# A change to a kernel

A Trainium2 kernel in raw Bass. Each change is traced through the code before it is run; then its result is given, and at the end why.

## The inputs

From the reference program:

~~~python
D_MODEL = 1024
BATCH = 1
SEQ = 256
DEPTH = 2
DEC_BATCH = 8
DEC_SEQ = 1
PAST_LEN = 2048
PAGE_SIZE = 128
N_MIXERS = 2
N_RET_LAYERS = (DEPTH + 1) // 2
N_GLA_LAYERS = DEPTH // 2
RET_HEADS = 4
RET_DK = D_MODEL // RET_HEADS
RET_DV = 2 * RET_DK
RET_CHUNK = 64
ROPE_BASE = 10000.0
GLA_HEADS = 4
GLA_DK = D_MODEL // (2 * GLA_HEADS)
GLA_DV = D_MODEL // GLA_HEADS
GLA_RANK = 16
GLA_TAU = 16.0
GLA_CHUNK = 16
N_EXPERTS = 64
TOP_K = 8
N_GROUPS = 8
TOPK_GROUPS = 4
D_EXPERT = D_MODEL // 4
D_SHARED = D_EXPERT
ROUTED_SCALE = 2.5
MOE_BLOCK = 128
EPS = 1e-6
kernel_name = "hybrid_retnet_gla_moe_adaln_step"
_drawn_inputs = setup_inputs
def setup_inputs(seed: int = 0) -> dict:
    key = jax.random.key(seed)
    ks = iter(jax.random.split(key, 40))
    def nrm(shape, scale):
        return jax.random.normal(next(ks), shape, jnp.float32) * scale
    def gain(shape):
        return 1.0 + nrm(shape, 0.02)
    D = D_MODEL
    ret_w = 2 * RET_HEADS * RET_DK + 2 * RET_HEADS * RET_DV
    gla_w = 2 * GLA_HEADS * GLA_DK + 2 * GLA_HEADS * GLA_DV
    return {
        "x_prompt": nrm((BATCH, SEQ, D), 1.0),
        "x_sample": nrm((DEC_BATCH, DEC_SEQ, D), 1.0),
        "state_ret": nrm((N_RET_LAYERS, DEC_BATCH, RET_HEADS, RET_DK, RET_DV), 0.1),
        "state_gla": nrm((N_GLA_LAYERS, DEC_BATCH, GLA_HEADS, GLA_DK, GLA_DV), 0.1),
        "c_prompt": nrm((BATCH, D), 1.0),
        "c_sample": nrm((DEC_BATCH, D), 1.0),
        "ret_w_in": nrm((N_RET_LAYERS, D, ret_w), D ** -0.5),
        "ret_norm_g": gain((N_RET_LAYERS, RET_HEADS * RET_DV)),
        "ret_w_out": nrm((N_RET_LAYERS, RET_HEADS * RET_DV, D), (RET_HEADS * RET_DV) ** -0.5),
        "gla_w_in": nrm((N_GLA_LAYERS, D, gla_w), D ** -0.5),
        "gla_w_a1": nrm((N_GLA_LAYERS, D, GLA_RANK), D ** -0.5),
        "gla_w_a2": nrm((N_GLA_LAYERS, GLA_RANK, GLA_HEADS * GLA_DK), GLA_RANK ** -0.5),
        "gla_b_a": nrm((N_GLA_LAYERS, GLA_HEADS * GLA_DK), 0.1),
        "gla_norm_g": gain((N_GLA_LAYERS, GLA_HEADS * GLA_DV)),
        "gla_w_out": nrm((N_GLA_LAYERS, GLA_HEADS * GLA_DV, D), (GLA_HEADS * GLA_DV) ** -0.5),
        "ada_w": nrm((DEPTH, D, 6 * D), 0.5 * D ** -0.5),
        "ada_b": nrm((DEPTH, 6 * D), 0.02),
        "norm_mix_g": gain((DEPTH, D)),
        "norm_ffn_g": gain((DEPTH, D)),
        "moe_w_router": nrm((DEPTH, D, N_EXPERTS), D ** -0.5),
        "moe_router_bias": nrm((DEPTH, N_EXPERTS), 0.01),
        "moe_w_gate": nrm((DEPTH, N_EXPERTS, D, D_EXPERT), D ** -0.5),
        "moe_w_up": nrm((DEPTH, N_EXPERTS, D, D_EXPERT), D ** -0.5),
        "moe_w_down": nrm((DEPTH, N_EXPERTS, D_EXPERT, D), D_EXPERT ** -0.5),
        "sh_w_gate": nrm((DEPTH, D, D_SHARED), D ** -0.5),
        "sh_w_up": nrm((DEPTH, D, D_SHARED), D ** -0.5),
        "sh_w_down": nrm((DEPTH, D_SHARED, D), D_SHARED ** -0.5),
        "final_norm_g": gain((D,)),
    }
def setup_inputs(seed=0):
    import zlib
    import numpy as np
    out = dict(_drawn_inputs(seed))
    spreads = {}
    factors = {'ret_norm_g': 2.702, 'gla_norm_g': 5.946, 'final_norm_g': 3.088}
    for name, (base, spread) in spreads.items():
        noise = np.random.default_rng([zlib.crc32(name.encode()), seed]).standard_normal(out[name].shape)
        drawn = base * np.exp(spread * noise) if base else spread * noise
        out[name] = __import__('jax').numpy.asarray(drawn.astype(out[name].dtype))
    for name, factor in factors.items():
        out[name] = (out[name] * factor).astype(out[name].dtype)
    return out
~~~

## The kernel

This version passes the check below. Parts that the changes do not touch are left out, as marked.

~~~python
import concourse.bass as bass
import numpy as np
from concourse import mybir
from contextlib import ExitStack
F32 = mybir.dt.float32
BF16 = mybir.dt.bfloat16
I32 = mybir.dt.int32
ALU = mybir.AluOpType
ACT = mybir.ActivationFunctionType
AX = mybir.AxisListType
P = 128
D = 1024
# ... lines 13 to 21 left out
GH, GDK, GDV = 4, 128, 256
# ... lines 23 to 25 left out
DE = D // 4
FC = DE // P
# ... lines 28 to 30 left out
XPAIRS = (XB + 1) // 2
# ... lines 32 to 80 left out
class Chain:
    def __init__(self, sem):
        self.sem, self.n = sem, 0
    def link(self, eng, ins):
        self.n += 1
        ins.then_inc(self.sem, 1)
        eng.wait_ge(self.sem, self.n)
class Core:
    pass
def build(nc, inp, out):
    ctx = ExitStack()
    with ctx:
# ... lines 93 to 102 left out
        k.gathered = [[nc.alloc_semaphore(name=f"moe{layer}_{n}") for n in ("rows_gathered", "extra_rows_gathered")]
# ... lines 104 to 106 left out
        k.sem = lambda name: k.mine.append(nc.alloc_semaphore(name=name)) or k.mine[-1]
# ... lines 108 to 137 left out
        for n, (what, _) in enumerate(k.plan):
# ... lines 139 to 190 left out
FIRST = 2
# ... lines 192 to 212 left out
def setup(k):
    nc, inp = k.nc, k.inp
    s_tab, s_in, s_cond = k.sem("tables_loaded"), k.sem("inputs_loaded"), k.sem("cond_loaded")
    s_silu, s_tr, s_cp = k.sem("cond_silu"), k.sem("inputs_transposed"), k.sem("transposed_copied")
# ... lines 217 to 221 left out
    with nc.Block() as block:
        @block.sync
        def _(sp):
# ... lines 225 to 231 left out
            for name, rows in (("ada_b", 96), ("norm_mix_g", 16), ("norm_ffn_g", 16), ("ret_norm_g", 16),
# ... lines 233 to 236 left out
                sp.dma_start(vn[at % P:at % P + rows, at // P, :], src).then_inc(s_in, 16)
                at += rows
# ... lines 239 to 244 left out
        def _(pe):
# ... lines 246 to 252 left out
            for t, rows in ((0, 128), (1, 36)):
                mm = nc.tensor.transpose(k.ps[:, 1, t * P:t * P + rows], vn[0:rows, t, :], k.ident[0:rows, 0:rows])
# ... lines 255 to 268 left out
            nc.vector.tensor_copy(k.before16[:, :], k.const("before"))
# ... lines 270 to 286 left out
def cond_transpose(k, out, rows):
    for m in range(2):
        mm = k.nc.tensor.transpose(out[:, m * P:(m + 1) * P], rows[:, m * P:(m + 1) * P], k.ident)
    return mm
def cond_store(k, layer, group, src):
    mod = k.mod[:, layer].rearrange("p g c s -> p (g c) s")
    bias = k.ada_b[:, layer].rearrange("p g c -> p (g c)")
    to = bass.ds(group * 8, 8)
    src = src[:, 0:256].rearrange("p (m j s) -> p j m s", m=2, j=4)[:, :, :, 0:NCOND]
    return k.nc.vector.tensor_tensor(mod[:, to, :].rearrange("p (j m) s -> p j m s", m=2), src,
                                     bias[:, to].rearrange("p (j m) -> p j m", m=2).unsqueeze(3)
# ... lines 298 to 301 left out
def conditioning(k):
    nc = k.nc
    s_row, s_tr, s_out = (k.sem(f"mod_{n}") for n in ("rows_out", "transposed", "out"))
    rows = k.scratch[:, 6000:6000 + FIRST * 256].rearrange("p (g n) -> p g n", g=FIRST)
    groups = [k.places["ada"][4 * g:4 * g + 4] for g in range(FIRST)]
    with nc.Block() as block:
# ... lines 308 to 311 left out
        def _(pe):
# ... lines 313 to 316 left out
            for g in range(FIRST):
                pe.wait_ge(s_row, g + 1)
                cond_transpose(k, k.ps[:, 4 + g], rows[:, g]).then_inc(s_tr, 1)
        @block.scalar
        def _(act):
            for g in range(FIRST):
                for n in groups[g]:
                    wait_used(k, act, n)
                nc.scalar.copy(rows[:, g], k.ps[:, g, 0:256]).then_inc(s_row, 1)
# ... lines 326 to 332 left out
class Norm:
    def __init__(self, k, layer, which, sq, tmp, root):
# ... lines 335 to 337 left out
        self.s_sq, self.s_sum, self.s_ms, self.s_rt, self.s_prod, self.s_h, self.s_samples = (
            k.sem(f"norm{tag}_{n}") for n in ("squared", "summed", "meansq", "root", "scaled", "chunk", "samples"))
# ... lines 340 to 381 left out
def norm(k, layer, which, fetch=None, old=()):
# ... lines 383 to 388 left out
    s_new = k.sem(f"norm{layer}{which}_experts_added")
# ... lines 390 to 433 left out
def retention(k):
# ... lines 435 to 437 left out
    def area(cols):
        at[0] += cols
        assert at[0] <= k.size
        return sc[:, at[0] - cols:at[0]]
# ... lines 442 to 463 left out
    s_rot, s_vc = k.sem("ret_rotated"), k.sem("ret_values_copied")
    s_row, s_crt, s_mod = k.sem("mod_later_rows_out"), k.sem("mod_later_transposed"), k.sem("mod_later_out")
    loads = k.places["ret_in"]
    groups = [k.places["ada"][4 * g:4 * g + 4] for g in range(FIRST, DEPTH * 6)]
    with nc.Block() as block:
# ... lines 469 to 499 left out
        def _(v):
            for t in range(16):
# ... lines 502 to 511 left out
                for j, (a, b) in enumerate(((x1, cos), (x2, sin), (x1, sin), (x2, cos))):
                    ins = nc.vector.scalar_tensor_tensor(tmp[:, j], a, scale, b, ALU.mult, ALU.mult)
                ins.then_inc(s_rot, 1)
# ... lines 515 to 521 left out
        def _(act):
            for t in range(16):
                if t >= 8:
                    wait_used(k, act, loads[t])
                    for m in range(2):
                        ins = nc.scalar.copy(vo[:, 2 * (t - 8) + m], k.ps[:, 2 * (t % 2) + m, 0:T])
                    ins.then_inc(s_vc, 1)
                if t in AFTER:
# ... lines 530 to 534 left out
                    nc.scalar.copy(cond_rows[:, g % 2], k.ps[:, 4 + g % 2, 0:256]).then_inc(s_row, 1)
    tr, trs, s_at, s_o, s_st = (k.sem(f"ret_{n}") for n in ("tokens_first", "keys_first", "scores", "heads", "state"))
    c_v, c_k, c_at, c_o, c_st = (k.sem(f"ret_{n}") for n in (
        "values_out", "keys_out", "scores_out", "heads_out", "state_out"))
    s_v3 = k.sem("ret_sample_values_split")
    c_out = k.stored["ret_state_stored"]
    with nc.Block() as block:
# ... lines 542 to 592 left out
        def _(act):
            for h in range(RH):
# ... lines 595 to 597 left out
                for j in range(2):
                    nc.scalar.copy(vn[:, h % 2, j, :], k.ps[:, j, :])
                nc.scalar.copy(vs[0:COPIES, h * RDV:(h + 1) * RDV], k.ps[0:COPIES, 3, :]).then_inc(c_v, 1)
                act.wait_ge(s_o, h + 1)
                for c in range(2):
                    ins = nc.scalar.copy(vo[:, 4 * h + 2 * c:4 * h + 2 * c + 2, 0:TP],
                                         k.ps[:, 5 + c, :].rearrange("p (c t) -> p c t", c=2))
                ins.then_inc(c_o, 1)
        @block.vector
        def _(v):
# ... lines 608 to 610 left out
            for h in range(RH):
# ... lines 612 to 614 left out
                for j in range(2):
                    ins = nc.vector.tensor_scalar(kn[:, h % 2, j, :], k.ps[:, 2, j * TP:(j + 1) * TP],
                                                  k.const("kdec")[:, j * RH + h:j * RH + h + 1], None, ALU.mult)
                ins.then_inc(c_k, 1)
# ... lines 619 to 640 left out
    s_bc, s_out, s_new, s_q, s_sil, s_cm, s_or, s_ot = (k.sem(f"ret_sample_{n}") for n in (
        "values_spread", "outer", "state_new", "read", "gate_silu", "compacted", "rows_out", "rows_transposed"))
    s_ldb = [k.sem(f"ret_sample_state_loaded{b}") for b in range(8)]
# ... lines 644 to 738 left out
def project_heads(k, tag, o, per, heads, gain, gate, center, n_out, width, layer):
# ... lines 740 to 743 left out
    s_mu, s_cen, s_sq, s_ss, s_ms, s_rt, s_rs, s_sc, s_on, s_add = (k.sem(f"{tag}_norm_{n}") for n in (
        "sums", "centered", "squared", "square_sums", "meansq", "root", "reciprocal", "scaled", "gated",
        "residual_added"))
    s_half = k.sem(f"{tag}_first_half_projected")
# ... lines 748 to 754 left out
    bank = lambda n: 4 + n if n < 4 else n - 4
    with nc.Block() as block:
# ... lines 757 to 763 left out
        def _(pe):
# ... lines 765 to 772 left out
            def product(n, c):
                w = slot(k, n_out + n // per_slot, width)
                m = n % per_slot
                mm = nc.tensor.matmul(k.ps[:, bank(n), 0:T], w[:, c, m * P:(m + 1) * P], o[:, c, :], start=(c == 0),
# ... lines 777 to 818 left out
        def _(v):
# ... lines 820 to 847 left out
            for n in range(outs):
# ... lines 849 to 852 left out
                add_gated(k, v, n, k.ps[:, bank(n), :], k.mod[:, layer, 2], small).then_inc(s_add, 1)
# ... lines 854 to 856 left out
def gla(k):
# ... lines 858 to 860 left out
    def area(cols):
        at[0] += cols
        assert at[0] <= k.size
        return sc[:, at[0] - cols:at[0]]
# ... lines 865 to 893 left out
    s_w, s_low, s_lowc, s_z, s_zc, s_qk, s_abs, s_exp, s_ln, s_cum, s_edge = (k.sem(f"gla_{n}") for n in (
# ... lines 895 to 900 left out
    with nc.Block() as block:
# ... lines 902 to 929 left out
        def _(act):
            act.wait_ge(s_low, 1)
            nc.scalar.copy(low, k.ps[0:RANK, 4, 0:T]).then_inc(s_lowc, 1)
# ... lines 933 to 936 left out
            for t in range(8):
                wait_used(k, act, n_in + t)
                for m in range(2):
                    n = 2 * t + m
                    src = k.ps[:, 2 * (t % 2) + m, 0:T]
                    if t < 2:
                        ins = nc.scalar.activation(q[:, n], src, ACT.Copy, scale=GDK ** -0.5)
                    elif t < 4:
                        ins = nc.scalar.copy(kk[:, n - 4], src)
                    else:
                        ins = nc.scalar.copy(vo[:, n - 8], src)
                    ins.then_inc(s_qk, 1)
# ... lines 949 to 959 left out
        def _(v):
            link = lambda ins: k.dve.link(v, ins)
# ... lines 962 to 976 left out
    tv, s_f, s_e, s_kt, s_a, s_s1, s_o, s_s2 = (k.sem(f"gla_{n}") for n in (
        "tokens_first", "factors", "decayed", "keys_first", "scores", "state_mid", "heads", "state_last"))
    c_v, c_k, c_a, c_s1, c_o, c_s2 = (k.sem(f"gla_{n}") for n in (
        "values_out", "keys_out", "scores_out", "state_mid_out", "heads_out", "state_out"))
    s_v3 = k.sem("gla_sample_values_split")
    c_out = k.stored["gla_state_stored"]
    with nc.Block() as block:
# ... lines 984 to 1025 left out
        def _(act):
# ... lines 1027 to 1040 left out
            for h in range(GH):
# ... lines 1042 to 1046 left out
                nc.scalar.copy(vn.rearrange("p j n -> p (j n)"), k.ps[:, 0, :])
                nc.scalar.copy(vs[0:COPIES, h * GDV:(h + 1) * GDV], k.ps[0:COPIES, 1, 0:GDV]).then_inc(c_v, 1)
                act.wait_ge(s_o, h + 1)
                nc.scalar.copy(vo[:, 2 * h:2 * h + 2, 0:TP], k.ps[:, 6, :].rearrange("p (c t) -> p c t", c=2))\
# ... lines 1051 to 1090 left out
    s_bc, s_out, s_new, s_q, s_sil, s_cm, s_or, s_ot = (k.sem(f"gla_sample_{n}") for n in (
        "values_spread", "outer", "state_new", "read", "gate_silu", "compacted", "rows_out", "rows_transposed"))
    s_ldb = [k.sem(f"gla_sample_state_loaded{b}") for b in range(2)]
# ... lines 1094 to 1182 left out
def final(k):
    nc, out = k.nc, k.out
    norm(k, DEPTH, 0)
    s_tr, s_cp, s_st = k.sem("y_token_major"), k.sem("y_copied"), k.sem("y_stored")
# ... lines 1187 to 1208 left out
def experts(k, layer):
# ... lines 1210 to 1212 left out
    def area(cols):
        at[0] += cols
        assert at[0] <= k.size, at[0]
        return sc[:, at[0] - cols:at[0]]
    tag = f"moe{layer}"
    PAIRS = EPI // 2
# ... lines 1219 to 1222 left out
    eye_w = area(PAIRS * TT * EW // 2).bitcast(BF16).rearrange("p (b t n) -> p b t n", b=PAIRS, t=TT)
    slot_token = area(PAIRS * T // 2).bitcast(BF16).rearrange("p (b t) -> p b t", b=PAIRS)
    sh_silu = sc[:, at[0]:at[0] + FC * T].rearrange("p (m t) -> p m t", m=FC)
    sh_hid = sc[:, at[0] + FC * T:at[0] + 2 * FC * T].rearrange("p (m t) -> p m t", m=FC)
    silu = area(PAIRS * DE).rearrange("p (b f) -> p b f", b=PAIRS)
    hid = area(PAIRS * DE).rearrange("p (b f) -> p b f", b=PAIRS)
    hid_t = area(PAIRS * DE).rearrange("p (b m s) -> p b m s", b=PAIRS, m=FC)
    row_area = area(PAIRS * 3 * D // 2)
    row_parts = row_area.bitcast(BF16).rearrange("p (b s d) -> p b s d", b=PAIRS, s=3)
    token_rows = row_area.rearrange("p (t d) -> p t d", t=TT)
    rest = area(2 * 512).rearrange("p (b n) -> p b n", b=2)
    acc = area(DC * T).rearrange("p (c t) -> p c t", c=DC)
    w_parts = area(TT * NE * 3 // 2).bitcast(BF16).rearrange("p (t e s) -> p t e s", t=TT, e=NE)
    own = area(PAIRS * TT * 6).rearrange("p (b t n) -> p b t n", b=PAIRS, t=TT)
    slot_weight = area(PAIRS)
    rows_at = area(PAIRS).bitcast(I32)
    wr = area(DC * NE).rearrange("p (c e) -> p c e", c=DC)
    bias = area(NE)
    score_t = area(T)[0:NE, :]
    def grid():
        return area(TT * NE).rearrange("p (t e) -> p t e", t=TT)
    score, biased, left, open_left, weight, w_rest, key = (grid() for _ in range(7))
    chosen = area(TT * NE // 2).bitcast(BF16).rearrange("p (t e) -> p t e", t=TT)
    picked, picked_key = (area(EPI * TT * NE).rearrange("p (b t e) -> p b t e", b=EPI, t=TT) for _ in range(2))
    w_picked = area(TT * NE * 3).rearrange("p (t e s) -> p t e s", t=TT, e=NE)
    best = area(TT * NG * 8).rearrange("p (t g n) -> p t g n", t=TT, g=NG)
    beats = area(TT * NG * NG).rearrange("p (t g n) -> p t g n", t=TT, g=NG)
    ties = w_rest.rearrange("p t (g n) -> p t g n", g=NG)
    gscore = area(TT * NG).rearrange("p (t g) -> p t g", t=TT)
    gmask = area(TT * NG).rearrange("p (t g) -> p t g", t=TT)
    top = area(TT * 8).rearrange("p (t n) -> p t n", t=TT)
# ... lines 1254 to 1257 left out
    extra = area(1 + XB).bitcast(I32)
# ... lines 1259 to 1272 left out
    s_w, s_log, s_sig, s_sc, s_rk, s_ch, s_nat, s_natc, s_kept = (k.sem(f"{tag}_{n}") for n in (
        "router_loaded", "logits", "scores", "scores_token_major", "ranks", "chosen", "token_major",
        "token_major_out", "rows_stored"))
    s_shs, s_shg, s_shh, s_shd, s_shx, s_eye, s_rkc, s_w0 = (k.sem(f"{tag}_{n}") for n in (
# ... lines 1277 to 1279 left out
    s_got, x_row = k.gathered[layer]
    (s_hot, s_idx, s_idxc, s_gat, g_even, g_odd, s_ht, s_htc, s_own, s_sil, s_hid, s_hidt, s_hidtc, s_dn,
     s_rhi, s_rest, s_mid, s_part, s_scat, s_add, s_count) = (k.sem(f"{tag}_{n}") for n in (
         "one_hot", "rows_listed", "rows_listed_out", "gathered", "gathered_out_even",
         "gathered_out_odd", "slots_first", "slots_first_out", "slot_weight", "silu", "hidden",
         "hidden_transposed", "hidden_transposed_out", "down", "row_high", "row_rest", "row_middle", "row_parts",
         "spread", "added", "extra_counted"))
    x_gu_load, x_dn_load = k.sem(f"{tag}_extra_gate_up_loaded"), k.sem(f"{tag}_extra_down_loaded")
    X_LOADS = [(0, 0), (1, 0), (0, 1), (1, 1), (2, 0), (2, 1)]
    KEPT = len(X_LOADS)
    x_slots = {load: (n_end + KEPT + i) % RING for i, load in enumerate(X_LOADS)}
    number = extra[0:1, 0:1]
    def place(kind, e):
        return n_moe + PLACE[(kind, e)]
    (x_hot, x_idx, x_idxc, x_gat, x_ht, x_got, x_tok, x_gu, x_sil, x_hid, x_hidt, x_hidtc, x_dn, x_hi,
     x_rest, x_part, x_scat, x_add, x_step, x_own, x_go) = (k.sem(f"{tag}_extra_{n}") for n in (
         "one_hot", "rows_listed", "rows_listed_out", "gathered", "slots_first", "gathered_out",
         "slots_first_out", "gate_up", "silu", "hidden", "hidden_transposed", "hidden_transposed_out", "down",
         "row_high", "row_rest", "row_parts", "spread", "added", "vector_step", "slot_weight", "listing_seen"))
    XSTEPS = 11
    def own_weights(p):
        return nc.vector.scalar_tensor_tensor(
            own[:, p], k.ps[:, 4 + p, 0:TT * EW].rearrange("p (t n) -> p t n", t=TT)[:, :, P:EW], 1.0,
            k.const("own").unsqueeze(1).to_broadcast([P, TT, 6]), ALU.mult, ALU.mult,
            accum_out=slot_weight[:, p:p + 1])
    def row_numbers(pairs, bank=4):
        return nc.vector.tensor_scalar(rows_at[:, 0:pairs],
                                       k.ps[:, bank:bank + pairs, IDX:IDX + 1].rearrange("p b n -> p (b n)"),
                                       -1.0, float(ABSENT), ALU.mult, ALU.add)
    def fetch_rows(pool, p, sem):
        pool.indirect_dma_start(xtok[:, p, :], None, h_rows[:, :],
                                bass.IndirectOffsetOnAxis(ap=rows_at[:, p:p + 1], axis=0),
                                bounds_check=ABSENT - 1, oob_is_err=False).then_inc(sem, 16)
    def place_tokens(v, i):
        steps = [0]
        def link(ins):
            steps[0] += 1
            ins.then_inc(x_step, 1)
            v.wait_ge(x_step, XSTEPS * i + steps[0])
        some, some_key = picked[:, 0:2], picked_key[:, 0:2]
        keys = key.unsqueeze(1).to_broadcast([P, 2, TT, NE])
        bound = lambda a: a.unsqueeze(2).unsqueeze(3).to_broadcast([P, 2, TT, NE])
        nc.vector.tensor_tensor(some, keys, bound(low), ALU.is_ge)
        link(nc.vector.tensor_tensor(some_key, keys, bound(high), ALU.is_lt))
        link(nc.vector.tensor_tensor(some, some, some_key, ALU.mult))
        link(nc.vector.tensor_tensor(some_key, some, keys, ALU.mult))
        link(nc.vector.tensor_reduce(found[:, 0:2], some_key, AX.X, ALU.add))
        link(nc.vector.tensor_tensor(found[:, 0:2], found[:, 0:2], low.unsqueeze(2).to_broadcast([P, 2, TT]),
# ... lines 1328 to 1340 left out
    def expert_weight(name, e):
        w = inp[name][layer].rearrange("e " + rows_of(name).format("e p"), p=P)
        return w[bass.ds(e, 1)].rearrange("o p k n -> (o p) k n")
# ... lines 1344 to 1348 left out
    def block_expert(sp, at):
        return sp.value_load(extra[0:1, at:at + 1] if isinstance(at, int) else extra[0:1, bass.ds(at, 1)],
# ... lines 1351 to 1354 left out
    with nc.Block() as block:
# ... lines 1356 to 1377 left out
            with sp.If(sp.value_load(number, min_val=0, max_val=XPAIRS - 2) > 0):
                load_extra(sp, X_LOADS, pair_experts(sp, 0))
        @block.gpsimd
        def _(pool):
            nc.gpsimd.memset(xtok, 0.0).then_inc(s_eye, 1)
            for p in range(PAIRS):
                for t in range(2):
                    nc.gpsimd.tensor_copy(eye_w[:, p, t, 0:P], ident16).then_inc(s_eye, 1)
                nc.gpsimd.tensor_copy(eye_w[:, p, 2, P - NS:P], ident16[:, 0:NS]).then_inc(s_eye, 1)
            pool.wait_ge(s_eye, 1 + 3 * PAIRS)
            pool.wait_ge(s_kept, 16 * TT)
            for r in range(LAST + 1):
                pool.wait_ge(s_idxc, r + 1)
                if r:
                    pool.wait_ge(s_gat, 4 * r)
                for p in range(PAIRS):
                    fetch_rows(pool, p, s_got)
        def list_rows(pe, r, bank=4):
            pe.wait_ge(s_hot, r + 1)
            for p in range(PAIRS):
                for t in range(TT):
                    mm = nc.tensor.matmul(k.ps[:, bank + p, IDX:IDX + 1],
                                          hot[:, t, 2 * p:2 * p + 2, :].rearrange("p e s -> p (e s)"),
                                          k.row16[:, t:t + 1], start=(t == 0), stop=(t == TT - 1))
            mm.then_inc(s_idx, 1)
        def gather(pe, r):
            pe.wait_ge(s_got, 16 * PAIRS * (r + 1))
            for q in range(2 * PAIRS):
                p, b = divmod(q, 2)
                if q >= 2:
                    pe.wait_ge(g_odd if b else g_even, 2 * r + 1)
                for c in range(4):
                    d0 = (4 * b + c) * P
                    mm = nc.tensor.transpose(k.ps[:, b, c * P:(c + 1) * P], xtok[:, p, d0:d0 + P], ident)
                mm.then_inc(s_gat, 1)
# ... lines 1413 to 1419 left out
        def slots_first(pe):
            for p in range(PAIRS):
                mm = spread_slots(pe, p)
            mm.then_inc(s_ht, 1)
# ... lines 1424 to 1434 left out
        def pe_round(pe, r, first, last, lists):
            pe.wait_ge(g_even, 2 * r + 2)
            pe.wait_ge(g_odd, 2 * r + 2)
            for p in range(PAIRS):
                for e in (2 * p, 2 * p + 1):
                    for name in ("moe_w_gate", "moe_w_up"):
                        n = place(name, e)
                        pe.wait_ge(k.ring_full[n % RING], 16 * (r + n // RING + 1))
                for j, name in enumerate(("moe_w_gate", "moe_w_up")):
                    for c in range(DC):
                        for e in (2 * p, 2 * p + 1):
                            n, lo = place(name, e), CAP * (e % 2)
                            mm = nc.tensor.matmul(k.ps[lo:lo + CAP, 2 + p, j * DE:(j + 1) * DE],
                                                  xg[:, p, c, lo:lo + CAP], slot(k, n, DE)[:, c, :],
# ... lines 1449 to 1456 stand in the diff
            for p in range(PAIRS):
                pe.wait_ge(s_hid, PAIRS * r + p + 1)
                for m in range(FC):
                    mm = nc.tensor.transpose(k.ps[:, 6 + p, m * P:(m + 1) * P],
                                             hid[:, p, m * P:(m + 1) * P], ident)
                mm.then_inc(s_hidt, 1)
            if not last:
                if not first:
                    pe.wait_ge(s_add, DC * r + DC)
                gather(pe, r + 1)
                pe.wait_ge(s_htc, r + 1)
                slots_first(pe)
            for p in range(PAIRS):
# ... lines 1470 to 1473 left out
                for half in range(2):
                    if p:
                        pe.wait_ge(s_rest, 4 * r + 2 * (p - 1) + half + 1)
                    for m in range(FC):
                        for e in (2 * p, 2 * p + 1):
                            n, lo = place("moe_w_down", e), CAP * (e % 2)
                            mm = nc.tensor.matmul(k.ps[lo:lo + CAP, 6 + half, :], hid_t[:, p, m, lo:lo + CAP],
                                                  slot(k, n, D)[:, m, half * 512:(half + 1) * 512],
                                                  start=(m == 0), stop=(m == FC - 1))
                            if half == 1 and m == FC - 1:
                                mm.then_inc(k.ring_free[n % RING], 1)
                            elif half == 0 and m == FC - 1 and e % 2:
                                mm.then_inc(s_dn, 1)
            if lists:
                list_rows(pe, r + 2)
        @block.tensor
        def _(pe):
# ... lines 1491 to 1518 left out
            shared(0, 0, range(DC)).then_inc(s_shg, 1)
            token_major(2, *TOKENS[2])
            shared(0, 1, range(DC)).then_inc(k.ring_free[n_sh % RING], 1)
            pe.wait_ge(s_ch, 1)
            for u in range(TT + 1):
                for s in range(min(u + 1, TT)):
                    mm = nc.tensor.matmul(k.ps[:, 1, u * NE:(u + 1) * NE],
                                          k.ones16[:, :] if s != u else k.before16[:, :], chosen[:, s, :],
                                          start=(s == 0), stop=(s == min(u, TT - 1)))
            mm.then_inc(s_rk, 1)
            wait_slot(k, pe, n_sh + 1)
            shared(1, 0, range(DC))
# ... lines 1531 to 1551 stand in the diff
                pe_round(pe, r, False, False, True)
            pe_round(pe, ROUNDS - 1, False, False, False)
            pe_round(pe, LAST, False, True, False)
            spread(pe, LAST)
        def one_hot(v, r):
            nc.vector.tensor_tensor(hot, left[:, :, bass.ds(r * EPI, EPI)].unsqueeze(3).to_broadcast([P, TT, EPI, CAP]),
                                    slot_number.unsqueeze(1).unsqueeze(1).to_broadcast([P, TT, EPI, CAP]),
                                    ALU.is_equal).then_inc(s_hot, 1)
        def round_weights(src):
            return nc.vector.tensor_copy(eye_w[:, :, :, P:EW], src.rearrange("p t (b e) s -> p b t (e s)", b=PAIRS))
        def take(eng, r, b, copy, sem):
            for p in range(PAIRS):
                eng.wait_ge(s_gat, 4 * r + 2 * p + b + 1)
                copy(xg[:, p, 4 * b:4 * b + 4, :].rearrange("p c n -> p (c n)"), k.ps[:, b, :]).then_inc(sem, 1)
        def rows_done(eng, r, p, half):
            if half == 0:
                eng.wait_ge(s_dn, PAIRS * r + p + 1)
# ... lines 1569 to 1575 stand in the diff
                link(nc.vector.scalar_tensor_tensor(blocks, count, CAP * j + 0.5, blocks, ALU.is_gt, ALU.add))
            link(nc.vector.tensor_tensor_scan(ends, ones[:, 0:NE], blocks, 0.0, ALU.mult, ALU.add))
            link(nc.vector.tensor_tensor(shift, ends, blocks, ALU.subtract))
# ... lines 1579 to 1584 stand in the diff
            link(nc.vector.tensor_reduce(found[0:1, 0, 0:1], lookup[0:1, 1:XPAIRS], AX.X, ALU.add))
            link(nc.vector.tensor_copy(extra[0:1, 0:1], found[0:1, 0, 0:1]))
            crossed = compare[0:1, 0:8 * NE].rearrange("p (b e) -> p b e", b=8)
            for b in range(0, XB, 8):
                link(nc.vector.tensor_tensor(crossed, ends[0:1, :].unsqueeze(1).to_broadcast([1, 8, NE]),
                                             iota[0:1, b:b + 8].unsqueeze(2).to_broadcast([1, 8, NE]), ALU.is_le))
                link(nc.vector.tensor_reduce(lookup[0:1, b:b + 8], crossed, AX.X, ALU.add))
            link(nc.vector.tensor_scalar(lookup[0:1, 0:XB], lookup[0:1, 0:XB], NE - 1.0, None, ALU.min))
            link(nc.vector.tensor_copy(extra[0:1, 1:1 + XB], lookup[0:1, 0:XB]))
            nc.vector.memset(limits[:, 0:1], 1.0 + EPI * CAP)
            nc.vector.memset(limits[:, 1:3], 1.0 + (EPI + 1) * CAP)
            nc.vector.memset(limits[:, 3:4], 1.0 + (EPI + 2) * CAP).then_inc(s_count, 1)
        def place_first(v):
            link = lambda ins: k.dve.link(v, ins)
            nc.vector.tensor_scalar(block_low, iota[:, 0:EPI], float(CAP), 1.0, ALU.mult, ALU.add)
            nc.vector.tensor_scalar(block_high, iota[:, 1:1 + EPI], float(CAP), 1.0, ALU.mult, ALU.add)
            link(nc.vector.tensor_scalar(block_base, iota[:, 0:EPI], float(CAP), None, ALU.mult))
            keys = key.unsqueeze(1).to_broadcast([P, EPI, TT, NE])
            bound = lambda a: a.unsqueeze(2).unsqueeze(3).to_broadcast([P, EPI, TT, NE])
            nc.vector.tensor_tensor(picked, keys, bound(block_low), ALU.is_ge)
            link(nc.vector.tensor_tensor(picked_key, keys, bound(block_high), ALU.is_lt))
            link(nc.vector.tensor_tensor(picked, picked, picked_key, ALU.mult))
            link(nc.vector.tensor_tensor(picked_key, picked, keys, ALU.mult))
            link(nc.vector.tensor_reduce(found, picked_key, AX.X, ALU.add))
            nc.vector.tensor_tensor(x_found, found, block_base.unsqueeze(2).to_broadcast([P, EPI, TT]), ALU.subtract)
            for j in range(EPI):
                link(nc.vector.tensor_tensor(w_picked, w_parts,
                                             picked[:, j].unsqueeze(3).to_broadcast([P, TT, NE, 3]), ALU.mult))
                link(nc.vector.tensor_reduce(w_sum[:, j], w_picked.rearrange("p t e s -> p t s e"), AX.X, ALU.add))
            link(nc.vector.tensor_copy(x_w.rearrange("p t b s -> p b t s"), w_sum))
        @block.vector
        def _(v):
            link = lambda ins: k.dve.link(v, ins)
# ... lines 1618 to 1627 left out
            for t in range(TT):
                for g in range(NG):
                    ins = nc.vector.max(out=best[:, t, g, :], in_=biased[:, t, g * 8:(g + 1) * 8])
            link(ins)
# ... lines 1632 to 1646 left out
            for t in range(TT):
                ins = nc.vector.max(out=top[:, t, :], in_=biased[:, t, :])
            link(ins)
            for t in range(TT):
                ins = nc.vector.match_replace(out=open_left[:, t, :], in_to_replace=top[:, t, :],
                                              in_values=biased[:, t, :], imm_value=-3.0e38)
            link(ins)
            nc.vector.tensor_tensor(chosen[0:NS, 2, :], open_left[0:NS, 2, :], biased[0:NS, 2, :], ALU.not_equal)
            nc.vector.tensor_tensor(chosen[:, 0:2], open_left[:, 0:2], biased[:, 0:2], ALU.not_equal).then_inc(s_ch, 1)
            v.wait_ge(s_ch, 1)
            v.wait_ge(s_rk, 1)
            ranks = k.ps[:, 1, 0:TT * NE].rearrange("p (t e) -> p t e", t=TT)
            link(nc.vector.scalar_tensor_tensor(left, ranks, 1.0, chosen, ALU.add, ALU.mult))
            one_hot(v, 0)
            link(nc.vector.tensor_copy(count, k.ps[:, 1, TT * NE:(TT + 1) * NE]))
            nc.vector.tensor_copy(score[0:NS, 2, :], scores[0:NS, 2, :])
            nc.vector.tensor_copy(score[:, 0:2], scores[:, 0:2]).then_inc(s_rkc, 1)
            v.wait_ge(s_rkc, 1)
            link(nc.vector.tensor_tensor(weight, score, chosen, ALU.mult))
            link(nc.vector.tensor_reduce(total, weight, AX.X, ALU.add))
            v.wait_ge(s_idx, 1)
            row_numbers(PAIRS, bank=6).then_inc(s_idxc, 1)
            link(nc.vector.tensor_scalar(w_sum[:, 0, :, 0], k.const("valid"), -1.0, 1.0, ALU.mult, ALU.add))
            link(nc.vector.tensor_tensor(total, total, w_sum[:, 0, :, 0], ALU.add))
            link(nc.vector.reciprocal(total, total))
            link(nc.vector.tensor_tensor(weight, weight, total.unsqueeze(2).to_broadcast([P, TT, NE]), ALU.mult))
            link(nc.vector.tensor_scalar(weight, weight, SCALE, None, ALU.mult))
            link(nc.vector.tensor_copy(w_parts[:, :, :, 0], weight))
            link(nc.vector.tensor_tensor(w_rest, weight, w_parts[:, :, :, 0], ALU.subtract))
            link(nc.vector.tensor_copy(w_parts[:, :, :, 1], w_rest))
            link(nc.vector.tensor_tensor(w_parts[:, :, :, 2], w_rest, w_parts[:, :, :, 1], ALU.subtract))
            round_weights(w_parts[:, :, 0:EPI, :]).then_inc(s_w0, 1)
            wait_used(k, v, n_sh + 1)
            for m in range(FC):
                v.wait_ge(s_shs, m + 1)
                nc.vector.tensor_tensor(sh_hid[:, m], sh_silu[:, m], k.ps[:, 4 + m, 0:T], ALU.mult).then_inc(s_shh, 1)
            def add_spread(r):
                v.wait_ge(s_add, DC * (r + 1))
                for c in range(DC):
                    v.wait_ge(s_scat, DC * r + c + 1)
                    nc.vector.tensor_tensor(acc[:, c, :], acc[:, c, :], k.ps[:, c % 2, 0:T], ALU.add).then_inc(s_add, 1)
            def next_slots(r):
                v.wait_ge(s_ht, r)
# ... lines 1690 to 1696 stand in the diff
                for p in range(PAIRS):
                    own_weights(p).then_inc(s_own, 1)
                v.wait_ge(s_own, PAIRS * r + PAIRS)
                for p in range(PAIRS):
                    v.wait_ge(s_sil, PAIRS * r + p + 1)
                    nc.vector.scalar_tensor_tensor(hid[:, p, :], silu[:, p, :], slot_weight[:, p:p + 1],
                                                   k.ps[:, 2 + p, DE:2 * DE], ALU.mult, ALU.mult).then_inc(s_hid, 1)
                if not first:
                    add_spread(r - 1)
                if not last:
                    take(v, r + 1, 0, nc.vector.tensor_copy, g_even)
                if slots:
                    slots(r + 2)
                for q in range(2 * PAIRS):
# ... lines 1711 to 1713 left out
                    if not first or q >= 2:
                        v.wait_ge(s_part, 4 * r + q - 1)
                    nc.vector.tensor_tensor(rest[:, half], k.ps[:, 6 + half, :], row_parts[:, p, 0, cols],
                                            ALU.subtract).then_inc(s_rest, 1)
                    v.wait_ge(s_rest, 4 * r + q + 1)
                    nc.vector.tensor_copy(row_parts[:, p, 1, cols], rest[:, half]).then_inc(s_mid, 1)
                    v.wait_ge(s_mid, 4 * r + q + 1)
                    nc.vector.tensor_tensor(row_parts[:, p, 2, cols], rest[:, half], row_parts[:, p, 1, cols],
                                            ALU.subtract).then_inc(s_part, 1)
            def extra_slots(r):
                v.wait_ge(s_ht, r)
                round_weights(x_w)
                nc.vector.tensor_tensor(hot.rearrange("p t b s -> p b t s"),
                                        x_found.unsqueeze(3).to_broadcast([P, EPI, TT, CAP]),
# ... lines 1728 to 1738 stand in the diff
            round_(ROUNDS - 1, False, False, True, None)
            round_(LAST, False, True, False, None)
            add_spread(LAST)
        @block.scalar
        def _(act):
            def token_rows_out(t, n):
                act.wait_ge(s_nat, t + 1)
                nc.scalar.copy(token_rows[0:n, t, :].rearrange("p (k q) -> p k q", k=DC),
                               k.ps[0:n, 6:8, :].rearrange("p b (q k) -> p k (b q)", k=DC)).then_inc(s_natc, 1)
                act.wait_ge(s_natc, t + 1)
                if t < 2:
                    act.dma_start(h_rows[2 * NS + t * P:2 * NS + (t + 1) * P, :], token_rows[:, t, :])\
# ... lines 1751 to 1759 left out
            for m in range(FC):
# ... lines 1761 to 1767 left out
            def slots_out(r):
                act.wait_ge(s_own, PAIRS * r + PAIRS)
                nc.scalar.copy(slot_token[:, :, 0:TP].rearrange("p b (t n) -> p b t n", t=2),
                               k.ps[:, 4:6, 0:2 * EW].rearrange("p b (t n) -> p b t n", t=2)[:, :, :, 0:P])
                nc.scalar.copy(slot_token[:, :, TP:T],
                               k.ps[:, 4:6, TT * EW - 6 - NS:TT * EW - 6]).then_inc(s_htc, 1)
            def round_(r, first, last):
# ... lines 1775 to 1778 left out
                if first:
                    act.wait_ge(s_ht, 1)
                else:
                    act.wait_ge(s_scat, DC * r)
                slots_out(r)
                for p in range(PAIRS):
                    act.wait_ge(s_hidt, PAIRS * r + p + 1)
                    nc.scalar.copy(hid_t[:, p].rearrange("p m s -> p (m s)"), k.ps[:, 6 + p, 0:DE])\
                        .then_inc(s_hidtc, 1)
                if not last:
                    take(act, r + 1, 1, nc.scalar.copy, g_odd)
                for q in range(2 * PAIRS):
                    p, half = divmod(q, 2)
                    rows_done(act, r, p, half)
                    nc.scalar.copy(row_parts[:, p, 0, half * 512:(half + 1) * 512], k.ps[:, 6 + half, :])\
                        .then_inc(s_rhi, 1)
            take(act, 0, 1, nc.scalar.copy, g_odd)
            for c in range(DC):
                if c < DC - 1:
                    act.wait_ge(s_shd, c + 1)
                else:
                    wait_used(k, act, n_sh + 2)
                nc.scalar.copy(acc[:, c, :], k.ps[:, DOWN_BANK[c % 4], 0:T]).then_inc(s_shx, 1)
            round_(0, True, False)
            with act.Fori(1, ROUNDS) as r:
                round_(r, False, False)
            round_(LAST, False, True)
    with nc.Block() as block:
        @block.sync
        def _(sp):
            pairs = sp.value_load(number, min_val=0, max_val=XPAIRS - 2)
            with sp.If(pairs > 1):
                with sp.Fori(1, pairs) as i:
                    which_ = pair_experts(sp, i)
                    sp.wait_ge(x_gu, i)
                    load_extra(sp, X_LOADS[0:4], which_)
                    sp.wait_ge(x_dn, 2 * i)
                    load_extra(sp, X_LOADS[4:6], which_)
        @block.gpsimd
        def _(pool):
            pairs = pool.value_load(number, min_val=0, max_val=XPAIRS - 2)
            with pool.If(pairs > 0):
                with pool.Fori(0, pairs) as i:
                    pool.wait_ge(x_idxc, i + 1)
                    pool.sem_inc(x_go, 1)
                    fetch_rows(pool, 0, x_row)
        @block.tensor
        def _(pe):
# ... lines 1827 to 1839 left out
            pairs = pe.value_load(number, min_val=0, max_val=XPAIRS - 2)
            with pe.If(pairs > 0):
                select(0)
                with pe.Fori(0, pairs) as i:
# ... lines 1844 to 1862 left out
                    for m in range(FC):
# ... lines 1864 to 1867 left out
                    for half in range(2):
                        for m in range(FC):
                            for j in range(2):
                                lo = CAP * j
                                mm = nc.tensor.matmul(k.ps[lo:lo + CAP, 6 + half, :], hid_t[:, 0, m, lo:lo + CAP],
                                                      slot(k, x_slots[2, j], D)[:, m, half * 512:(half + 1) * 512],
                                                      start=(m == 0), stop=(m == FC - 1))
# ... lines 1875 to 1886 left out
        def _(v):
            v.sem_inc(x_add, DC)
            pairs = v.value_load(number, min_val=0, max_val=XPAIRS - 2)
            with v.If(pairs > 0):
                place_tokens(v, 0)
                with v.Fori(0, pairs) as i:
                    v.wait_ge(x_idx, i + 1)
                    row_numbers(1, bank=5).then_inc(x_idxc, 1)
# ... lines 1895 to 1918 left out
        def _(act):
            pairs = act.value_load(number, min_val=0, max_val=XPAIRS - 2)
            with act.If(pairs > 0):
                with act.Fori(0, pairs) as i:
                    for b in range(2):
                        act.wait_ge(x_gat, 2 * i + b + 1)
                        nc.scalar.copy(xg[:, 0, 4 * b:4 * b + 4, :].rearrange("p c n -> p (c n)"), k.ps[:, b, :])\
# ... lines 1926 to 1928 left out
                    nc.scalar.copy(slot_token[:, 0, 0:TP].rearrange("p (t n) -> p t n", t=2),
                                   k.ps[:, 4, 0:2 * EW].rearrange("p (t n) -> p t n", t=2)[:, :, 0:P])
                    nc.scalar.copy(slot_token[:, 0, TP:T], k.ps[:, 4, TT * EW - 6 - NS:TT * EW - 6])\
# ... lines 1932 to 1935 left out
                    nc.scalar.copy(hid_t[:, 0].rearrange("p m s -> p (m s)"), k.ps[:, 3, 0:DE]).then_inc(x_hidtc, 1)
                    for half in range(2):
                        act.wait_ge(x_dn, 2 * i + half + 1)
                        nc.scalar.copy(row_parts[:, 0, 0, half * 512:(half + 1) * 512], k.ps[:, 6 + half, :])\
# ... lines 1940 to 1963 left out
~~~

## The check

Each version is built for the chip and then run in the instruction-level simulator with its race detector on. The run must end, and the outputs must be finite and agree with the reference within bounds. A version can fail by a data race, a semaphore race, a deadlock, NaN or inf, wrong values, a read of memory that it has not written, or a refusal by the build. The simulator fills memory that was never written with NaN and refuses most reads of bytes that still belong to an earlier tile. The race detector takes semaphore waits and drains, with what follows from them, as order. Queue order serves between TensorE's matmuls and transposes, except in the row-tile case below; on another engine it does not order a compute instruction's write after an earlier compute instruction's read, whatever the distance. It also counts as data races, when nothing orders them, two engines on one PSUM bank and 32-partition quadrant, reads included; two matmuls from different row tiles of one tiling mode into one bank and quadrant; and two Pool instructions in which different Q7 cores both read or both write the same 16 partitions, the cores being counted from each operand's start partition. A wait on an engine's compute instruction covers its earlier compute instructions. Most reads of SBUF or PSUM bytes last written under another tensor's name are refused, padding included.

## Change 1, to the kernel above

~~~diff
--- before.py
+++ after.py
@@ -1235,7 +1235,7 @@
     w_parts = area(TT * NE * 3 // 2).bitcast(BF16).rearrange("p (t e s) -> p t e s", t=TT, e=NE)
     own = area(PAIRS * TT * 6).rearrange("p (b t n) -> p b t n", b=PAIRS, t=TT)
     slot_weight = area(PAIRS)
-    rows_at = area(PAIRS).bitcast(I32)
+    rows_at, first_rows_at = (area(PAIRS).bitcast(I32) for _ in range(2))
     wr = area(DC * NE).rearrange("p (c e) -> p c e", c=DC)
     bias = area(NE)
     score_t = area(T)[0:NE, :]
@@ -1302,13 +1302,13 @@
             own[:, p], k.ps[:, 4 + p, 0:TT * EW].rearrange("p (t n) -> p t n", t=TT)[:, :, P:EW], 1.0,
             k.const("own").unsqueeze(1).to_broadcast([P, TT, 6]), ALU.mult, ALU.mult,
             accum_out=slot_weight[:, p:p + 1])
-    def row_numbers(pairs, bank=4):
-        return nc.vector.tensor_scalar(rows_at[:, 0:pairs],
+    def row_numbers(pairs, bank=4, to=rows_at):
+        return nc.vector.tensor_scalar(to[:, 0:pairs],
                                        k.ps[:, bank:bank + pairs, IDX:IDX + 1].rearrange("p b n -> p (b n)"),
                                        -1.0, float(ABSENT), ALU.mult, ALU.add)
-    def fetch_rows(pool, p, sem):
+    def fetch_rows(pool, p, sem, rows=rows_at):
         pool.indirect_dma_start(xtok[:, p, :], None, h_rows[:, :],
-                                bass.IndirectOffsetOnAxis(ap=rows_at[:, p:p + 1], axis=0),
+                                bass.IndirectOffsetOnAxis(ap=rows[:, p:p + 1], axis=0),
                                 bounds_check=ABSENT - 1, oob_is_err=False).then_inc(sem, 16)
     def place_tokens(v, i):
         steps = [0]
@@ -1391,7 +1391,7 @@
                 if r:
                     pool.wait_ge(s_gat, 4 * r)
                 for p in range(PAIRS):
-                    fetch_rows(pool, p, s_got)
+                    fetch_rows(pool, p, s_got, rows_at if r else first_rows_at)
         def list_rows(pe, r, bank=4):
             pe.wait_ge(s_hot, r + 1)
             for p in range(PAIRS):
@@ -1449,8 +1449,6 @@
                                                   start=(c == 0), stop=(c == DC - 1))
                             if c == DC - 1:
                                 mm.then_inc(k.ring_free[n % RING], 1)
-                if first and p == 0:
-                    list_rows(pe, 1)
             if not first:
                 spread(pe, r - 1)
                 pe.wait_ge(s_part, 4 * r)
@@ -1531,21 +1529,24 @@
             pe.wait_ge(s_natc, TT)
             list_rows(pe, 0, bank=6)
             shared(1, 1, range(DC)).then_inc(k.ring_free[(n_sh + 1) % RING], 1)
-            pe.wait_ge(s_rkc, 1)
-            gather(pe, 0)
+            pe.wait_ge(s_eye, 1 + 3 * PAIRS)
+            pe.wait_ge(s_w0, 1)
+            pe.wait_ge(s_shh, FC)
+            slots_first(pe)
             wait_slot(k, pe, n_sh + 2)
-            pe.wait_ge(s_shh, FC)
             w = slot(k, n_sh + 2, D)
+            pe.wait_ge(s_idxc, 1)
             for c in range(DC):
+                if c == 4:
+                    list_rows(pe, 1, bank=0)
                 if c >= 4:
                     pe.wait_ge(s_shx, c - 3)
                 for m in range(FC):
                     mm = nc.tensor.matmul(k.ps[:, DOWN_BANK[c % 4], 0:T], w[:, m, c * P:(c + 1) * P], sh_hid[:, m],
                                           start=(m == 0), stop=(m == FC - 1))
                 mm.then_inc(s_shd if c < DC - 1 else k.ring_free[(n_sh + 2) % RING], 1)
-            pe.wait_ge(s_eye, 1 + 3 * PAIRS)
-            pe.wait_ge(s_w0, 1)
-            slots_first(pe)
+            pe.wait_ge(s_idxc, 2)
+            gather(pe, 0)
             pe.wait_ge(s_shx, DC)
             pe_round(pe, 0, True, False, True)
             with pe.Fori(1, ROUNDS - 1) as r:
@@ -1569,7 +1570,7 @@
             else:
                 n = place("moe_w_down", 2 * p + 1)
                 eng.wait_ge(k.ring_free[n % RING], r + n // RING + 1)
-        def count_extra(v):
+        def count_blocks(v):
             link = lambda ins: k.dve.link(v, ins)
             link(nc.vector.tensor_scalar(blocks, count, CAP + 0.5, None, ALU.is_gt))
             for j in range(2, (T - 1) // CAP + 1):
@@ -1579,6 +1580,8 @@
             link(nc.vector.tensor_scalar(shift, shift, float(CAP), -float(CAP), ALU.mult, ALU.add))
             link(nc.vector.tensor_tensor(key, left, shift.unsqueeze(1).to_broadcast([P, TT, NE]), ALU.add))
             link(nc.vector.scalar_tensor_tensor(key, left, CAP + 0.5, key, ALU.is_gt, ALU.mult))
+        def find_experts(v):
+            link = lambda ins: k.dve.link(v, ins)
             link(nc.vector.tensor_scalar(lookup[0:1, 0:1], ends[0:1, NE - 1:NE], -float(EPI), None, ALU.add))
             link(nc.vector.tensor_scalar(lookup[0:1, 1:XPAIRS], iota[0:1, 0:XPAIRS - 1], 2.0, lookup[0:1, 0:1],
                                          ALU.mult, ALU.is_lt))
@@ -1665,7 +1668,7 @@
             link(nc.vector.tensor_tensor(weight, score, chosen, ALU.mult))
             link(nc.vector.tensor_reduce(total, weight, AX.X, ALU.add))
             v.wait_ge(s_idx, 1)
-            row_numbers(PAIRS, bank=6).then_inc(s_idxc, 1)
+            row_numbers(PAIRS, bank=6, to=first_rows_at).then_inc(s_idxc, 1)
             link(nc.vector.tensor_scalar(w_sum[:, 0, :, 0], k.const("valid"), -1.0, 1.0, ALU.mult, ALU.add))
             link(nc.vector.tensor_tensor(total, total, w_sum[:, 0, :, 0], ALU.add))
             link(nc.vector.reciprocal(total, total))
@@ -1690,7 +1693,7 @@
                 round_weights(w_parts[:, :, bass.ds(r * EPI, EPI), :])
                 one_hot(v, r)
             def round_(r, first, last, lists, slots):
-                if lists:
+                if lists and not first:
                     v.wait_ge(s_idx, r + 2)
                     row_numbers(PAIRS).then_inc(s_idxc, 1)
                 v.wait_ge(s_ht, r + 1)
@@ -1728,11 +1731,14 @@
                                         slot_number.unsqueeze(1).unsqueeze(1).to_broadcast([P, EPI, TT, CAP]),
                                         ALU.is_equal).then_inc(s_hot, 1)
             v.sem_inc(s_add, DC)
+            next_slots(1)
+            v.wait_ge(s_idx, 2)
+            row_numbers(PAIRS, bank=0).then_inc(s_idxc, 1)
+            count_blocks(v)
             take(v, 0, 0, nc.vector.tensor_copy, g_even)
-            next_slots(1)
-            count_extra(v)
+            find_experts(v)
+            place_first(v)
             round_(0, True, False, True, next_slots)
-            place_first(v)
             with v.Fori(1, ROUNDS - 2) as r:
                 round_(r, False, False, True, next_slots)
             round_(ROUNDS - 2, False, False, True, extra_slots)
@@ -1792,13 +1798,13 @@
                     rows_done(act, r, p, half)
                     nc.scalar.copy(row_parts[:, p, 0, half * 512:(half + 1) * 512], k.ps[:, 6 + half, :])\
                         .then_inc(s_rhi, 1)
-            take(act, 0, 1, nc.scalar.copy, g_odd)
             for c in range(DC):
                 if c < DC - 1:
                     act.wait_ge(s_shd, c + 1)
                 else:
                     wait_used(k, act, n_sh + 2)
                 nc.scalar.copy(acc[:, c, :], k.ps[:, DOWN_BANK[c % 4], 0:T]).then_inc(s_shx, 1)
+            take(act, 0, 1, nc.scalar.copy, g_odd)
             round_(0, True, False)
             with act.Fori(1, ROUNDS) as r:
                 round_(r, False, False)
~~~

### Trace

1. The hunks in order.
- `rows_at, first_rows_at`: two areas of PAIRS columns instead of one.
- `row_numbers` gains `to`; `fetch_rows` gains `rows`. The Pool loop uses `first_rows_at` for r = 0 and `rows_at` afterwards.
- `pe_round`: `list_rows(pe, 1)` is removed from round 0 (it used banks 4 and 5).
- Tensor prologue: `slots_first` moves before the shared down products, `list_rows(pe, 1, bank=0)` goes in at c == 4, `gather(pe, 0)` moves after them. The wait on `s_rkc` goes; waits on `s_idxc` 1 and 2 arrive.
- `count_extra` splits into `count_blocks` and `find_experts`.
- The first `row_numbers` writes `first_rows_at`; `round_` lists only when `not first`.
- Vector prologue reordered: `next_slots(1)`, wait `s_idx` 2, `row_numbers(PAIRS, bank=0)`, `count_blocks`, `take`, `find_experts`, `place_first`, round 0.
- Scalar: `take(act, 0, 1, ...)` moves after the eight `acc` copies.

2. Names and space. With PAIRS = 2 (`EPI // 2`; four EPI columns fill two pairs), the growth is 2 fp32 columns, 8 bytes per partition. `k.size` is not printed, so the total cannot be formed. The default arguments `to=rows_at` and `rows=rows_at` are evaluated after the assignment. `first_rows_at[:, 0:2]` is written by `row_numbers(PAIRS, bank=6, to=first_rows_at)` before `s_idxc` 1, and Pool waits `s_idxc` 1 before reading it. `rows_at` is written before `s_idxc` 2, and Pool waits for 2 at r = 1. Both reads are covered.

3. Does the second `row_numbers` overwrite offsets that a gather DMA is still reading? It now runs before gather 0, so round 0's fetch may be in flight; it reads `first_rows_at` while `rows_at` is written. Round 2's list overwrites `rows_at` after `v.wait_ge(s_idx, 3)` in `round_(1)`. PE reaches that third increment at the end of `pe_round(0)`, after `gather(pe, 1)` passed `pe.wait_ge(s_got, 16 * PAIRS * (r + 1))` = 64. All four fetches have then completed in full, which the Trainium skill's DMA page asks for. Closed.

4. Which banks are in `DOWN_BANK`? Its definition is left out, but the passing version bounds it. There, `gather(pe, 0)` ended with vector and scalar `take` copies of banks 0 and 1 still pending, and c = 0..3 waited on neither `g_even` 2 nor `g_odd` 2. A down product into bank 0 or 1 would have been a race. Then `slots_first` wrote banks 4 and 5 with only `s_shx` 4 seen, while the copies for c = 4..7 could be running. So 4 and 5 are excluded as well, and 2, 3, 6, 7 remain.

5. Down products in the new order. Banks 6 and 7 hold list 0 until the vector reads it: `pe.wait_ge(s_idxc, 1)` now stands before the loop, replacing the order that `gather` gave through `s_got`. `token_rows_out` also reads banks 6 and 7, and `pe.wait_ge(s_natc, TT)` comes earlier. Any reader of the shared gate in banks 2 and 3 feeds `s_shs`, then `s_shh`, which PE waits for at FC. `sh_hid` is complete by the same wait.

6. `slots_first` moved early. It writes banks 4 and 5, where `k.ps[:, 4 + m, 0:T]` held the shared up product; `pe.wait_ge(s_shh, FC)` stands first. Its inputs: the identity parts by `s_eye` 1 + 3 * PAIRS, the weights by `s_w0`, `hot` by the `s_hot` 1 wait in `list_rows(pe, 0, bank=6)`. By step 4 the down products leave banks 4 and 5 alone, and list 1 no longer goes there. `own_weights` and `slots_out` therefore find round 0's values in round 0.

7. The removed wait on `s_rkc`. It protected the ranks, `count` and perhaps `scores`, read by the vector from low banks. The next PE write to banks 0 and 1 is `list_rows(pe, 1, bank=0)`, opening with `pe.wait_ge(s_hot, 2)`. That second `s_hot` comes from `next_slots(1)`, later on the vector than the `s_rkc` copies, and a wait covers earlier instructions of that engine. `slots_first` is likewise after `s_shh`, later than those copies. Closed.

8. `next_slots(1)` overwrites `eye_w[..., P:EW]` and `hot`. Its `v.wait_ge(s_ht, 1)` follows PE's `slots_first`, which came after `list_rows(0)`; both reads have finished. Afterwards `list_rows(1)` needs `s_hot` 2, and `slots_first` for round 1 lies later on PE, so the new `eye_w` is covered by the same wait. `next_slots(2)` in round 0 waits `s_ht` 2, after that second read.

9. Banks 0 and 1 after list 1. PE increments `s_idx` to 2; the vector waits 2 and reads `IDX` of banks 0 and 1. PE may be writing banks 2, 3, 6, 7 then, so there is no collision. `pe.wait_ge(s_idxc, 2)` precedes `gather(pe, 0)`, which overwrites banks 0 and 1. The accumulation groups of `list_rows` run one after another in each bank, and the down groups are in other banks than list 1, so first-matmul clearing, which the Trainium skill's PSUM page puts at a bank by quadrants, hurts nothing.

10. Is there a cycle? PE at c == 4 waits `s_hot` 2; the vector needs `s_ht` 1, already issued by PE. The vector waits `s_idx` 2, given at c == 4. PE at c = 4..7 waits `s_shx` 1..4 from the scalar, which no longer sits in `take` first. The scalar's last copy needs the `ring_free` increment of c = 7, which PE gives before gather. Gather needs `s_got` 32: Pool needs `s_idxc` 1 and `s_kept`. Gather q = 2 needs `g_even` 1, from the vector's `take` after `count_blocks`; q = 3 needs `g_odd` 1, from the scalar after its copies. The vector's `take` needs only `s_gat` 1 and 3. Pool at r = 1 needs `s_idxc` 2 and `s_gat` 4. All advance.

11. Counts. `s_idx`: 1, 2, then `list_rows(pe, 2)` at the end of round 0 gives 3; `round_(1)` waits r + 2 = 3. In round 0 the `not first` guard skips the listing already done. `s_idxc`: 1, 2, then 3 in round 1, as Pool waits r + 1. Round r in the middle: PE lists r + 2 at its end, giving `s_idx` r + 3, which `round_(r + 1)` awaits. The last list, number LAST, still comes from round ROUNDS - 2. `s_hot` keeps one increment per list, each from the vector alone.

12. Round 0's first use of banks 2, 3, 6, 7: `pe.wait_ge(s_shx, DC)` still stands before `pe_round`. `gather(pe, 1)` writes banks 0 and 1 after `g_even` 2 and `g_odd` 2.

13. Vector order inside the split. `count_blocks` ends with a linked `key`; `find_experts` reads `ends`, linked before. The only unlinked tail is the `limits` memsets; `place_first` reads none of them in the printed lines, and it followed them unlinked by buffer in the old order with round 0 between. Could `place_first` damage something round 0 needs? It writes `picked`, `picked_key`, `w_picked`, `w_sum`, `found`, `x_found`, `x_w` and the block bounds. Round 0 reads `left`, `w_parts`, `slot_weight`, `hid` and `row_parts`, and the printed areas among these are distinct. `found` held the pair count, but the linked copy into `extra` consumed it first. Could round 0 damage `x_w` or `x_found`? Rounds 1 onward write the same buffers as round 0, and those already ran after `place_first`. Where `blocks`, `ends`, `compare`, `x_w` and the block bounds lie is left out.

14. The riskiest new access is the write of list 1 into banks 0 and 1 between down products; it is closed ahead by `pe.wait_ge(s_hot, 2)` and behind by `pe.wait_ge(s_idxc, 2)`. No fault was found; the remaining doubt is the unseen aliasing of small vector buffers and the 8 bytes of space. The forecast is that the version passes.

Verdict before the run: it passes the check (chance of passing: 90 in 100).

### Result

The version passed the check. It also gave the right result on a Trainium2 chip.

## Why change 1 passed

A near version deadlocked:

~~~text
DeadlockException: Deadlock detected!
simulate(): machine quiescent with 61 timeline(s) still parked — deadlock:
  core 0 I-3076: parked on SemWait { wait: SyncWait { sync_type: semaphore, id: 122, ant_name: Some("ring_free10"), wait_mode: sem_ge_imm, wait_value: Some(7), wait_reg: None }, receive_overhead_ns: 0 }
  core 0 I-3296: parked on SemWait { wait: SyncWait { sync_type: semaphore, id: 228, ant_name: Some("moe0_gathered"), wait_mode: sem_ge_imm, wait_value: Some(4), wait_reg: None }, receive_overhead_ns: 8 }
[cut]
~~~

From that version to this one (the hunks that bear on the fault; 5 others are left out):

~~~diff
--- before.py
+++ after.py
@@ -1800,5 +1799,4 @@
                     nc.scalar.copy(row_parts[:, p, 0, half * 512:(half + 1) * 512], k.ps[:, 6 + half, :])\
                         .then_inc(s_rhi, 1)
-            take(act, 0, 1, nc.scalar.copy, g_odd)
             for c in range(DC):
                 if c < DC - 1:
@@ -1807,4 +1805,5 @@
                     wait_used(k, act, n_sh + 2)
                 nc.scalar.copy(acc[:, c, :], k.ps[:, DOWN_BANK[c % 4], 0:T]).then_inc(s_shx, 1)
+            take(act, 0, 1, nc.scalar.copy, g_odd)
             round_(0, True, False)
             with act.Fori(1, ROUNDS) as r:
~~~

The easiest place to break is the scalar order around `take(act, 0, 1, nc.scalar.copy, g_odd)`, because `gather(pe, 0)` now follows the shared down products.

In the near version the take stood before the `acc` copies. Its first wait is `s_gat` >= 2, and only gather increments `s_gat`. PE, before gather, stops at c == 4 on `pe.wait_ge(s_shx, c - 3)`, that is `s_shx` >= 1, which the scalar gives only after the take. Each waits for the other. Before change 1, gather came before the down products, so the early take was fed.

The message fits. The parked wait `moe0_gathered` >= 4 is likely Pool's `pool.wait_ge(s_gat, 4 * r)` at r = 1; Pool passes `s_idxc` >= 2 first, so list 1 and its row numbers were already done. The wait on `ring_free10` is likely a weight load held up behind. The two waits printed are neither member of the cycle; the rest of the message is cut.

In this version the take follows the copies, so `nc.scalar.copy(acc[:, c, :], ...)` raises `s_shx`, PE reaches gather, and the take is fed. The rule, from the code: a wait must not precede, on its engine, the increment its producer needs first.

The trace in hindsight. The forecast was right. Step 10 decided it: the scalar "no longer sits in `take` first", PE needs `s_shx` 1..4 at c = 4..7, and gather then feeds both takes; recounted, these hold. Step 4 inferred `DOWN_BANK` from the passing order; steps 5 and 6 lean on left-out shared-expert lines; step 13 left the aliasing of small vector buffers open. The simulator pass and the right result on the chip settle the space doubt and show no damage from the aliasing in those runs.

To carry over. When a gather is moved behind a loop that waits on another engine's copies, check that this engine does not wait for the gather before making those copies.
